# A change to a kernel

A Trainium2 kernel in raw Bass. Each change is traced through the code before it is run; then its result is given, and at the end why.

## The inputs

From the reference program:

~~~python
D_MODEL = 2048
BATCH = 1
SEQ = 256
DEPTH = 2
HEAD_DIM = 64
DIFF_HEADS = 8
DIFF_QK = 2 * DIFF_HEADS * HEAD_DIM
DIFF_V_DIM = 2 * HEAD_DIM
DIFF_V = DIFF_HEADS * DIFF_V_DIM
Q_BLOCK = 128
SWA_Q_HEADS = 16
SWA_KV_HEADS = 2
SWA_GROUP = SWA_Q_HEADS // SWA_KV_HEADS
SWA_WINDOW = 128
SWA_BLOCK = 128
SWA_Q = SWA_Q_HEADS * HEAD_DIM
SWA_KV = SWA_KV_HEADS * HEAD_DIM
EVEN_SPLITS = [DIFF_QK, DIFF_QK, DIFF_V, SWA_Q, SWA_KV, SWA_KV]
EVEN_IN = sum(EVEN_SPLITS)
MIX_WIDTH = DIFF_V + SWA_Q
LRU_WIDTH = D_MODEL
LRU_BLOCKS = 8
LRU_BLOCK_DIM = LRU_WIDTH // LRU_BLOCKS
CONV_WIDTH = 4
LRU_C = 8.0
D_FF = 4 * D_MODEL
N_EVEN = (DEPTH + 1) // 2
N_ODD = DEPTH // 2
EPS = 1e-6
DEPTH_2 = 1
ATTN_WIDTH = D_MODEL // 2
SSM_WIDTH = D_MODEL - ATTN_WIDTH
HEAD_DIM_2 = 128
N_HEADS = ATTN_WIDTH // HEAD_DIM_2
ROT_DIM = HEAD_DIM_2 // 4
ROPE_THETA = 500000.0
DILATED_PATTERNS = ((128, 1), (512, 4), (2048, 16))
ATT_BLOCK = 128
SSM_GROUP = 16
SSM_STATE = 64
DT_MIN = 1e-3
def setup_inputs(seed=0):
    out = dict(first_inputs(seed))
    for name, value in second_inputs(seed + 1).items():
        if name != "x":
            out[name + "_2"] = value
    return out
def setup_inputs(seed=0):
    import zlib
    import numpy as np
    out = dict(_drawn_inputs(seed))
    spreads = {}
    factors = {'even_sinks': 3.428,
     'odd_gate_b': 8.0,
     'norm1_g_2': 8.0,
     'a_re_2': 64.0,
     'a_im_2': 57.04,
     'log_dt_2': 64.0,
     'b_re_2': 64.0,
     'b_im_2': 64.0,
     'c_re_2': 64.0,
     'c_im_2': 64.0,
     'b_glu_2': 28.19,
     'norm2_g_2': 7.657,
     'final_g_2': 7.766}
    for name, (base, spread) in spreads.items():
        noise = np.random.default_rng([zlib.crc32(name.encode()), seed]).standard_normal(out[name].shape)
        drawn = base * np.exp(spread * noise) if base else spread * noise
        out[name] = __import__('jax').numpy.asarray(drawn.astype(out[name].dtype))
    for name, factor in factors.items():
        out[name] = (out[name] * factor).astype(out[name].dtype)
    return out
~~~

## The kernel

This version passes the check below. Parts that the changes do not touch are left out, as marked.

~~~python
from collections import namedtuple
from contextlib import ExitStack, contextmanager
import math
import numpy as np
import concourse.bass as bass
# ... lines 6 to 11 stand in the diff
P = 128
SEQ = 256
M = SEQ // P
D = 2048
KT = D // P
CH = 512
# ... lines 18 to 32 left out
C_ARE, C_AIM, C_LDT = 256, 288, 320
# ... lines 34 to 37 left out
SEMAPHORES = {
    "x_loaded0": "the first quarter of x's columns is in SBUF",
# ... lines 40 to 42 left out
    "loaded": "the identity and the first norm's gain are in SBUF (16 a DMA)",
    "rows_loaded": "the parameters that are turned are in SBUF (16 a DMA)",
    "params_loaded": "the other parameters are in SBUF (16 a DMA)",
    "masks_loaded": "the dilated attention's mask and counts are in SBUF",
# ... lines 47 to 53 left out
    "zeros_ready": "ht_h's first two tiles are zero",
    "rows_ready": "dt's rows stand beside the other parameters' rows",
    "eps_ready": "eps_col and guard are written",
    "params_turned": "the parameters are turned in PSUM",
    "col_ready": "the turned parameters, and exp(log dt), are in SBUF",
    "hi_ready": "scalar: the hi part of a unit is written",
    "lo_ready": "vector: the lo part of a unit is written, its slot of the ring is free",
    "unit_used": "tensor: the products with a unit are done, its hi and lo slots are free",
    "half_used": "tensor: the products of a chunk's first token tile are done",
    "half_free_act": "scalar has read a chunk's first token tile out of PSUM",
    "half_free_dve": "vector has read a chunk's first token tile out of PSUM",
    "psum_free_act": "scalar has read a chunk out of its PSUM pair",
    "psum_free_dve": "vector has read a chunk out of its PSUM pair",
    "staged": "vector: a chunk is staged for its turn (squared, gelu or rotary applied)",
# ... lines 68 to 73 stand in the diff
    "tot_ready": "vector: the tokens' sums of squares are added up",
    "root_ready": "scalar: root of the mean square + eps",
    "rs_ready": "vector: its reciprocal, the stage's rms factors",
    "gain_loaded0": "an even chunk of a gain is on all partitions (16 a chunk)",
    "gain_loaded1": "the same for an odd chunk",
    "gain_used": "vector: it is multiplied in",
    "x_ready": "vector: a chunk of the residual stream (of a token tile, in a lead with a norm) is up to date",
    "end_added": "vector: the first half of the last chunk's second token tile is added to x",
    "out_ready_dve": "vector: a chunk of the last two of a token tile is normed",
    "out_ready_act": "scalar: a chunk of the first two",
# ... lines 84 to 88 left out
    "a_qk_hi": "scalar: the hi parts of a pair of heads' q, and of its k in two blocks of a diagonal",
    "a_qk_lo": "vector: their lo parts",
    "a_scores": "tensor: scores of an item of the first layer's attention",
    "a_biased": "vector: scaled, masked, and their maximum is taken; their banks are free",
    "a_exp": "scalar: exp and its sums",
    "a_probs": "vector: the difference of a pair's probabilities, or 1 / sum with the sink",
    "a_scaled": "scalar: a window item's probabilities times 1 / sum",
    "a_turned": "tensor: the probabilities are turned in PSUM",
    "a_copied": "vector: and copied to SBUF",
    "a_mixed": "tensor: the product with v is in PSUM",
    "a_out": "scalar: and in SBUF",
    "o_root": "scalar: roots of the mean squares of some heads",
    "o_normed": "vector: these heads' outputs are normed",
    "o_turned": "tensor: and turned in PSUM",
    "o_hi": "scalar: their hi part",
    "o_lo": "vector: their lo part",
    "w_hi": "scalar: the hi part of two tiles of the window attention",
# ... lines 106 to 110 left out
    "gated": "gpsimd: input gate times xc of a part",
    "gate_free": "scalar: a gate of a part is out of PSUM",
# ... lines 113 to 116 left out
    "lru_driven": "vector: sqrt(1 - a^2) times the gated input of a part",
    "lru_scanned": "vector: the scan of a part",
    "lru_z": "vector: the scan times the y branch",
    "b_raw_loaded": "S5's B is in SBUF",
    "s5_dt": "scalar: exp(log dt)",
    "s5_asked": "gpsimd: the arguments of S5's exp and sin, and |lambda|^2",
    "s5_given": "scalar: their exp and sin",
    "s5_recip": "vector: 1 / |lambda|^2",
    "c_loaded": "a group's C is in SBUF (64 a group)",
    "b_padded": "gpsimd: a group's B and a B at their places among zeros",
    "b_turned": "tensor: these and C are turned in PSUM",
    "b_copied": "scalar: the turned B and a B are in SBUF",
    "c_copied": "scalar: the turned C is in SBUF",
    "c_scaled": "gpsimd: and C a",
    "k0_ready": "tensor: C B of a group is in PSUM",
    "k0_copied": "scalar: and in SBUF",
# ... lines 133 to 135 left out
    "rot_stored": "a group's rotations are",
    "b_zeroed": "gpsimd: b_w and decays are zero",
    "decayed": "scalar: a group's decays are in decays, zero at each state's first place",
    "b_loaded": "a group's B is back in SBUF (128 a group)",
    "cw_loaded": "a group's C is (16 a group)",
    "rot_loaded0": "an even group's rotations are (16 a group)",
    "rot_loaded1": "an odd group's rotations are (16 a group)",
# ... lines 143 to 145 left out
    "bu_summed": "vector: and its two parts are added up",
    "scanned": "vector: a group's scans",
    "rot_used": "vector: they are turned forth, the rotations are read",
# ... lines 149 to 155 left out
    "y_hi": "scalar: the hi part of two tiles of it",
    "y_lo": "vector: the lo part",
    "gate_ready": "scalar: the tanh of the glu's gate, of two tiles",
    "z_ready": "vector: four times the gate times gelu(y)",
    "z_hi": "scalar: the hi part of two tiles of that",
    "z_lo": "vector: the lo part",
    "d_scores": "tensor: scores of an item of the dilated attention",
    "d_biased": "vector: scaled, masked, and their maximum; the bank is free",
    "d_exp": "scalar: exp",
    "d_probs": "vector: times the counts, summed, 1 / sum",
    "d_scaled": "scalar: times 1 / sum",
# ... lines 167 to 177 left out
TILES = ((0, 0), (1, 0), (0, 1), (1, 1), (2, 0), (2, 1), (3, 0), (3, 1))
# ... lines 179 to 183 left out
    def add(self, name, k=1):
        self.n[name] = self.n.get(name, 0) + k
        return self.at(name)
    def any(self, name, back=0):
        return self.n.get(name, 0) > back
    def at(self, name, back=0):
        value = self.n.get(name, 0) - back
        return value if self.turn is None or not self.stride.get(name) else self.turn * self.stride[name] + value
    @contextmanager
    def loop(self, turn, trips, **stride):
        before = dict(self.n)
# ... lines 195 to 201 left out
def build(nc, i, out):
# ... lines 203 to 213 left out
    with ExitStack() as ctx:
        base = 18688
        K = 1024
        def at(name, offset, shape, dt=F32):
            return nc.alloc_sbuf_tensor_at(name, [P] + shape, dt, offset=base + int(offset * K))
# ... lines 219 to 224 left out
        xres, acc = at("xres", 128, [M, D]), at("acc", 144, [M, D])
        stg, tmp = at("stg", 160, [M, CH]), at("tmp", 164, [M, CH])
# ... lines 227 to 238 left out
        v_swa, k_swa = at("v_swa", 189, [M, P]), at("k_swa", 190, [2, SEQ])
        prow = at("prow", 190, [3, P])
        o_diff, junk = at("o_diff", 192, [M, 1024]), at("junk", 200, [P])
        qk0, v0 = at("qk0", 96, [24, SEQ]), at("v0", 120, [M, 1024])
# ... lines 243 to 247 left out
        qk2, v2, u2 = at("qk2", 96, [16, SEQ]), at("v2", 112, [M, 1024]), at("u2", 120, [8, SEQ])
# ... lines 249 to 258 left out
        h_re, t_1, t_2, g_re = (s5_v[:, j].rearrange("p (j n) -> p j n", j=4) for j in range(4))
        g_im, h_im = at("g_im", 187.5, [4, HALF])[:], at("h_im", 189.5, [4, HALF])[:]
        decays = at("decays", 200, [4, HALF])
        b_w, c_w = at("b_w", 177, [4, 2, P]), at("c_w", 185, [5, P])
# ... lines 263 to 268 stand in the diff
        turn_ps = ctx.enter_context(nc.psum_tensor("turn_ps", [P, 4, SEQ], F32))
        misc_ps = ctx.enter_context(nc.psum_tensor("misc_ps", [P, 2, CH], F32))
        scratch_b = nc.dram_tensor("scratch_b", (8, P, 4 * P), F32).ap()
        scratch_c = nc.dram_tensor("scratch_c", (8, P, 5 * P), F32).ap()
        scratch_r = nc.dram_tensor("scratch_r", (8, P, 8 * HALF), F32).ap()
        sems = {name: ctx.enter_context(nc.semaphore(name)) for name in SEMAPHORES}
# ... lines 275 to 283 left out
        ITEMS = [(pr, m) for pr in range(4) for m in range(M)]
# ... lines 285 to 292 left out
        def pairs(ap):
            return ap.rearrange("p k (two n) -> p k n two", two=2)
        def natural(ap):
            return ap.rearrange("p k (n two) -> p k n two", two=2)
# ... lines 297 to 300 left out
        HEADS = ([("window", pr, m) for pr in range(8) for m in range(M)]
                 + [("diff", pr, m) for pr in range(8) for m in range(M)])
# ... lines 303 to 325 left out
        def roots(a, e):
            return stat[:, SUB:SUB + 16].rearrange("p (m h) -> p m h", m=M)[:, :, a:e]
        class Program:
            BANKS = ((turn_ps[:].rearrange("p (a two) s -> p a (two s)", two=2), pair[0][:]), (pair[1][:], misc_ps[:]))
            TURNED = ("copy", "relu2", "gelu", "rope", "up", "kv")
            BY = {"kv": "psum_free_act", "copy": "psum_free_act", "relu2": "psum_free_act", "gelu": "psum_free_act",
                  "rope": "psum_free_act", "tokens": "psum_free_act", "silu": "psum_free_act",
                  "sum": "psum_free_dve", "first": "psum_free_dve", "up": "psum_free_dve", "add": "psum_free_dve", "set": "psum_free_dve", "into": "psum_free_dve"}
            STAGED = {"kv": "psum_free_act", "copy": "psum_free_act", "up": "psum_free_dve",
# ... lines 335 to 340 left out
                    with self.T.loop(turn, trips, **stride):
                        yield turn
            def nothing(self, *_, **__):
                pass
# ... lines 345 to 350 stand in the diff
                return 4 if prev.kind == "rope" or prev.kind == "gelu" == kind else min(3, units - 2)
            def lead_psum(self, k):
                if k % 3 == 0:
# ... lines 354 to 361 left out
            HALF = {"psum_free_act": "half_free_act", "psum_free_dve": "half_free_dve"}
# ... lines 363 to 365 left out
        class Sync(Program):
# ... lines 367 to 375 left out
            def params(self, step):
                if step == 0:
                    for dst, src in (
# ... lines 379 to 390 left out
                    ):
                        self.eng.dma_start(dst, src).then_inc(sems["rows_loaded"], 16)
                    return
                for dst, src in (
# ... lines 395 to 403 left out
                ):
                    self.eng.dma_start(dst, src).then_inc(sems["params_loaded"], 16)
            def unit(self, src, width=CH):
# ... lines 407 to 410 left out
                self.eng.dma_start(dst, src).then_inc(sems[f"raw{u % RAW_SLOTS}"], 16)
                self.T.add("unit")
            def chunk(self, kind, w, units=8, width=CH, lead=None, slot=None, prep=None, order=None, **_):
                src, t0, col0 = w
                if lead and lead.kind == "post":
                    self.T.add("x_ready", len(TILES))
                cols = slice(col0, col0 + width) if isinstance(col0, int) else bass.ds(col0, width)
                for j in range(units):
# ... lines 419 to 423 left out
                    tiles = slice(t0 + k, t0 + k + each) if isinstance(t0, int) else bass.ds(t0 + k, each)
                    self.unit(src[:, tiles, cols], width)
# ... lines 426 to 506 left out
            def final(self):
# ... lines 508 to 514 left out
                self.eng.wait_ge(sems["stored"], 16 * 4 * M)
        class Scalar(Program):
            unsquared = None
            def setup(self):
# ... lines 519 to 524 left out
                nc.scalar.activation(col[:, 0:32], misc_ps[:, 0, 0:32], ACT.Copy).then_inc(sems["col_ready"], 1)
# ... lines 526 to 537 left out
            def conv(self):
# ... lines 539 to 545 left out
                nc.scalar.activation(hi[:, r], raw[:, slot], ACT.Copy).then_inc(sems["hi_ready"], 1)
                T.add("unit")
            def evac(self, kind, ps, m, dst=None, width=CH):
                T, by = self.T, self.BY[kind]
# ... lines 550 to 553 left out
                if by == "psum_free_act":
# ... lines 555 to 572 left out
                    a.then_inc(sems[by if m else self.HALF[by]], 1)
                if m == 0:
                    return
                if kind == "gelu":
                    self.eng.wait_ge(sems[by], T.at(by))
                    nc.scalar.activation(tmp[:], stg[:], ACT.Square).then_inc(sems["gelu_a"], 1)
# ... lines 579 to 587 left out
            def square_sums(self, n):
                self.eng.wait_ge(sems["psum_free_dve"], self.T.at("psum_free_dve"))
                self.eng.wait_ge(sems["squared"], self.T.at("squared"))
                for m in range(M):
                    a = nc.scalar.activation(stg[:, m], acc[:, m, n * CH:(n + 1) * CH], ACT.Square,
# ... lines 593 to 595 left out
            def split(self, to):
# ... lines 597 to 600 left out
                    self.eng.wait_ge(sems["split_done"], T.at("split_done"))
# ... lines 602 to 606 left out
                elif to[0] == "lru":
                    pass
                elif to[0] in ("plain", "halves"):
                    self.eng.wait_ge(sems["turned"], T.at("turned"))
                    if to[0] == "plain":
                        a = nc.scalar.activation(to[1], turn_ps[:], ACT.Copy)
                    else:
                        a = nc.scalar.activation(to[1].rearrange("p k (two n) -> p k two n", two=2),
                                                 turn_ps[:].rearrange("p k (n two) -> p k two n", two=2), ACT.Copy)
                    a.then_inc(sems["split_done"], 1)
                    if to[0] == "halves" and not self.paired:
                        self.eng.wait_ge(sems["split_done"], T.at("split_done", -1))
                        self.pair_up(0)
                elif to[0] is not None:
                    self.eng.wait_ge(sems["turned"], T.at("turned"))
                    nc.scalar.activation(to[0], turn_ps[:], ACT.Copy).then_inc(sems["split_hi"], 1)
                    T.add("split_hi")
# ... lines 624 to 632 left out
            def split_conv(self, to):
                T, done = self.T, "conv_done" if to[0] == "conv" else "lru_z"
                self.eng.wait_ge(sems[done], T.add(done))
                nc.scalar.activation(ht_h[:, to[1]:to[1] + 4], conv_o[:], ACT.Copy, scale=1.0 if to[0] == "conv" else 0.5
                                     ).then_inc(sems["split_hi"], 1)
                T.add("split_hi")
            def chunk(self, kind, w, units=8, width=CH, prev=None, lead=None, to=None, dst=None, n=0, ss=True,
                      more=False, final=False, gate=None, lru=None, constant=False, slot=None, slot1=None, prep=None, bank=0,
                      stage=None, tail=False, parts=(), xlead=None, order=None, **_):
                T, ps = self.T, pair[bank]
                T.add("pe", units)
# ... lines 644 to 650 left out
                else:
                    at = self.turn_slot(prev, units, kind)
                    for j in range(units - AHEAD + 1 if tail else units):
                        if j == units - 1 and kind != "flip":
# ... lines 655 to 674 left out
                        if j == (0 if units == 4 else 1) and self.unsquared is not None:
# ... lines 676 to 679 left out
                        if j == (4 if units == 8 else 1) and stage is not None and n < NCH - 1:
                            for k in ((0, 1) if n == 0 else (n + 1,)):
                                name, l = STAGES[stage]
                                self.load_gain(4 * stage + k, i[name][l, k * CH:(k + 1) * CH])
# ... lines 684 to 690 stand in the diff
                        if j == 3 and prev and prev.kind == "flip":
                            self.flip_hi(prev)
                        if prev and (prev.to[0], j) in (("conv", at + 3), ("lru", at + 2)):
                            self.split_conv(prev.to)
# ... lines 695 to 698 left out
                        if j in (1, 2) and gate is not None:
                            self.gate(gate, j - 1)
# ... lines 701 to 712 left out
                    return
                if final:
                    return
                if kind in self.TURNED:
# ... lines 717 to 722 stand in the diff
                self.eng.wait_ge(sems["split_done"], T.at("split_done"))
                for half, banks in enumerate(self.BANKS[prev.width % 2]):
                    a = nc.scalar.activation(halves[:, half], banks[:, :, SEQ:2 * SEQ], ACT.Copy)
                a.then_inc(sems["flip_read"], 1)
            def flip_hi(self, prev):
                T = self.T
                self.eng.wait_ge(sems["staged"], T.add("staged"))
                nc.scalar.activation(prev.to[0], stg[:].rearrange("p m (f s) -> p (m f) s", s=SEQ), ACT.Copy
                                     ).then_inc(sems["split_hi"], 1)
                T.add("split_hi")
                T.add("split_done")
            def load_gain(self, q, src):
# ... lines 735 to 738 left out
                nc.scalar.dma_start(gains[q % 2], src.partition_broadcast(P)).then_inc(sems[f"gain_loaded{q % 2}"], 16)
# ... lines 740 to 783 left out
            def out_square(self, m):
                T, free = self.T, ("half_free_dve", "psum_free_dve")[m]
                self.eng.wait_ge(sems[free], T.at(free))
                self.eng.wait_ge(sems["squared"], T.at("squared"))
                nc.scalar.activation(stg[:, m], acc[:, m, 3 * CH:4 * CH], ACT.Square, accum_out=st(SS + 4 * m + 3)
                                     ).then_inc(sems["squared"], 1)
                T.add("squared")
            def x_square(self, half, m):
                T, w = self.T, 2 * CH
                self.eng.wait_ge(sems["x_ready"], T.n["x_base"] + TILES.index((2 * half + 1, m)) + 1)
                self.eng.wait_ge(sems["squared"], T.at("squared"))
                nc.scalar.activation(stg[:].rearrange("p m n -> p (m n)"), xres[:, m, half * w:(half + 1) * w], ACT.Square,
                                     accum_out=st(SSX + 4 * m + half)).then_inc(sems["squared"], 1)
                T.add("squared")
            def part_square(self, p):
                self.eng.wait_ge(sems["psum_free_dve"], self.T.at("psum_free_dve"))
                self.eng.wait_ge(sems["squared"], self.T.at("squared"))
                for m in range(M):
                    a = nc.scalar.activation(stg[:, m], xres[:, m, p * CH:(p + 1) * CH], ACT.Square,
# ... lines 803 to 805 left out
            def late_hi(self, lead, p, plain=False):
                T, src = self.T, self.late_psum(p, plain)
                for h in range(2):
                    self.eng.wait_ge(sems["turned"], T.add("turned"))
                    for k in range(2):
                        t = 4 * p + 2 * h + k
                        c = lead.gain_col + t
                        a = nc.scalar.activation(lead.x_hi[:, t], src[h][:, k], ACT.Copy, scale=col[:, c:c + 1])
                    a.then_inc(sems["split_hi"], 1)
                    T.add("split_hi")
# ... lines 816 to 821 left out
            def tile_hi(self, lead, p, m):
                T, src, tok = self.T, self.lead_psum(TILES.index((p, m))), slice(m * P, (m + 1) * P)
                for h in range(2):
# ... lines 825 to 829 left out
                    a.then_inc(sems["split_hi"], 1)
# ... lines 831 to 837 left out
            def first_hi(self, lead, n):
                T, src = self.T, self.part_psum(n)
                self.eng.wait_ge(sems["turned"], T.add("turned"))
                for k in range(4):
# ... lines 842 to 844 left out
                    if k % 2:
                        a.then_inc(sems["split_hi"], 1)
# ... lines 847 to 871 left out
            def gate(self, c, g):
# ... lines 873 to 927 left out
                    self.eng.wait_ge(sems["split_done"], self.T.at("split_done"))
# ... lines 929 to 984 left out
            def prepare(self, g, j):
                if j == 3 and g < 8:
# ... lines 987 to 992 left out
                    for ri in range(2):
                        turned = pair[1][:, 1, ri * P:(ri + 1) * P].rearrange("p (j h q) -> p j h q", h=2, q=16)
                        to = c_out[:, ri].rearrange("p (j h q) -> p j h q", h=2, q=16)
                        for h in range(2):
                            half = slice(64 * h, 64 * h + 64)
# ... lines 998 to 1017 left out
                    self.eng.wait_ge(sems["split_done"], self.T.at("split_done"))
# ... lines 1019 to 1065 left out
            def y_hi(self, n):
                tiles = slice(2 * Y_ORDER[n], 2 * Y_ORDER[n] + 2)
                self.eng.wait_ge(sems["y_gelu"], (1, 1, 2, 3)[n])
                nc.scalar.activation(natural(yt_h[:, tiles]), pairs(u2[:, tiles]), ACT.Copy).then_inc(sems["y_hi"], 1)
# ... lines 1070 to 1079 left out
            def glu_gate(self, half):
                self.eng.wait_ge(sems["unit_used"], self.glu_base + 4 * half + 4)
# ... lines 1082 to 1112 left out
            def final(self):
                T = self.T
                for m in range(M):
# ... lines 1116 to 1130 left out
                    for n in range(2):
                        y = acc[:, m, n * CH:(n + 1) * CH]
                        nc.scalar.activation(y, y, ACT.Copy, scale=st(RS + m)).then_inc(sems["out_ready_act"], 1)
                self.eng.wait_ge(sems["out_ready_act"], 4)
                nc.scalar.dma_start(out_v[:, 1, CH:2 * CH], acc[:, 1, CH:2 * CH]).then_inc(sems["stored"], 16)
        class Vector(Program):
# ... lines 1137 to 1153 left out
            def conv(self):
# ... lines 1155 to 1159 left out
                nc.vector.tensor_tensor(lo[:, r], raw[:, slot], hi[:, r].bitcast(F32),
                                        ALU.subtract).then_inc(sems["lo_ready"], 1)
                T.add("unit")
            def evac(self, kind, ps, m, dst=None, width=CH, pe=None):
                T, by = self.T, self.BY[kind]
                if m == 0:
                    self.half_chunk(kind)
                else:
                    T.add(by)
                if by == "psum_free_act":
                    if m == 0:
                        return
                    if kind == "relu2":
                        self.eng.wait_ge(sems[by], T.at(by))
                        nc.vector.tensor_tensor(stg[:], stg[:], stg[:], ALU.mult).then_inc(sems["staged"], 1)
                        T.add("staged")
                    elif kind == "gelu":
                        self.eng.wait_ge(sems["gelu_a"], T.add("gelu_a"))
                        nc.vector.scalar_tensor_tensor(tmp[:], tmp[:], GELU_1 / GELU_3, stg[:], ALU.add, ALU.mult
                                                       ).then_inc(sems["gelu_b"], 1)
                        T.add("gelu_b")
                    elif kind == "rope":
                        self.rope()
                    return
                if m == 0:
                    if kind == "up":
# ... lines 1186 to 1189 left out
                if kind == "up":
                    a = nc.vector.scalar_tensor_tensor(stg[:, m], ps[:, m], st(RS + m), stg[:, m], ALU.mult, ALU.mult)
                elif kind == "first":
                    a = nc.vector.tensor_scalar(dst[:, m], ps[:, m], st(RS2 + m), None, ALU.mult)
                elif kind == "sum":
                    a = nc.vector.scalar_tensor_tensor(dst[:, m], ps[:, m], st(RS2 + m), dst[:, m], ALU.mult, ALU.add)
                elif kind == "set":
# ... lines 1197 to 1199 left out
                a.then_inc(sems[by if m else self.HALF[by]], 1)
            def gelu_finish(self):
                T = self.T
                self.eng.wait_ge(sems["gelu_a"], T.add("gelu_a"))
                nc.vector.scalar_tensor_tensor(stg[:], tmp[:], 1.0, stg[:], ALU.add, ALU.mult).then_inc(sems["staged"], 1)
                T.add("staged")
            def rope(self):
                self.eng.wait_ge(sems["psum_free_act"], self.T.at("psum_free_act"))
                heads = stg[:].rearrange("p m (h d) -> p m h d", d=P)
                x1, x2 = heads[:, :, :, 0:16], heads[:, :, :, 16:32]
                q = tmp[:].rearrange("p m n -> p (m n)")[:, 0:512].rearrange("p (a m h d) -> p a m h d", a=4, m=M, h=4)
                for a, (xx, t) in enumerate(((x1, K_COS), (x2, K_SIN), (x2, K_COS), (x1, K_SIN))):
                    c = small[:, t:t + 32].rearrange("p (m d) -> p m d", m=M).unsqueeze(2).to_broadcast([P, M, 4, 16])
# ... lines 1213 to 1215 left out
                nc.vector.tensor_tensor(x1, q[:, 0], q[:, 1], ALU.subtract)
# ... lines 1217 to 1219 left out
            def split(self, to):
# ... lines 1221 to 1237 left out
                    a = nc.vector.tensor_copy(to[1], turn_ps[:, 0:to[1].shape[1]])
                else:
                    self.eng.wait_ge(sems["split_hi"], T.add("split_hi"))
# ... lines 1241 to 1246 stand in the diff
                for half, banks in enumerate(self.BANKS[prev.width % 2]):
                    a = nc.vector.tensor_tensor(sums[:, half], banks[:, :, 0:SEQ], sums[:, half], ALU.add)
                a.then_inc(sems["summed"], 1)
                T.add("summed")
            def flip_square(self, prev):
                T = self.T
                self.eng.wait_ge(sems["summed"], T.at("summed"))
                nc.vector.scalar_tensor_tensor(stg[:], stg[:], 0.0, stg[:], ALU.max, ALU.mult).then_inc(sems["staged"], 1)
                T.add("staged")
            def flip_lo(self, prev):
                T = self.T
                self.eng.wait_ge(sems["split_hi"], T.add("split_hi"))
                nc.vector.tensor_tensor(prev.to[1], stg[:].rearrange("p m (f s) -> p (m f) s", s=SEQ),
                                        prev.to[0].bitcast(F32), ALU.subtract).then_inc(sems["split_done"], 1)
# ... lines 1261 to 1279 left out
            def split_conv(self, to):
                T, kind, t0 = self.T, *to
                self.eng.wait_ge(sems["split_hi"], T.add("split_hi"))
                to_l, to_h = ht_l[:, t0:t0 + 4], ht_h[:, t0:t0 + 4].bitcast(F32)
                if kind == "conv":
                    a = nc.vector.tensor_tensor(to_l, conv_o[:], to_h, ALU.subtract)
                else:
                    a = nc.vector.scalar_tensor_tensor(to_l, conv_o[:], 0.5, to_h, ALU.mult, ALU.subtract)
                a.then_inc(sems["split_done"], 1)
            def chunk(self, kind, w, units=8, width=CH, prev=None, lead=None, to=None, dst=None, n=0, ss=True,
                      more=False, final=False, gate=None, lru=None, constant=False, slot=None, slot1=None, bank=0,
                      stage=None, tail=False, parts=(), xlead=None, order=None, **_):
                T, ps = self.T, pair[bank]
                T.add("pe", units)
# ... lines 1294 to 1300 left out
                else:
                    at = self.turn_slot(prev, units, kind)
                    for j in range(units - AHEAD + 1 if tail else units):
                        if j == units - 1 and kind != "flip":
# ... lines 1305 to 1309 left out
                        if lead and j == units - 3:
# ... lines 1311 to 1315 left out
                            self.heads_at(slot1 + j)
                        if order and j >= WINDOW_AT:
                            self.split_window(j - WINDOW_AT)
                        if j == 2 and final and n:
# ... lines 1320 to 1326 stand in the diff
                        if prev and prev.to[0] == "conv" and j in (at + 1, at + 2):
                            self.conv_tap(prev.to[1], j - at)
                        if prev and (prev.to[0], j) in (("conv", at + 3), ("lru", at + 2)):
                            self.split_conv(prev.to)
# ... lines 1331 to 1364 left out
            def post_lead(self, lead):
# ... lines 1366 to 1395 left out
                halves = st(SSX, 8).rearrange("p (m n) -> p m n", m=M)[:, :, 0:2]
                nc.vector.tensor_reduce(st(TOT, M), halves, AX_X, ALU.add).then_inc(sems["tot_ready"], 1)
# ... lines 1398 to 1400 left out
                nc.vector.reciprocal(st(RS, M), st(ROOT, M)).then_inc(sems["rs_ready"], 1)
                self.eng.wait_ge(sems["rs_ready"], T.add("rs_ready"))
                nc.vector.tensor_tensor(st(RS2, M), st(RS, M), st(RS, M), ALU.mult).then_inc(sems["dve_step"], 1)
# ... lines 1404 to 1415 left out
            def apply_gain(self, n):
# ... lines 1417 to 1419 left out
                nc.vector.tensor_tensor(acc[:, :, cols], acc[:, :, cols], gains[n % 2].unsqueeze(1).to_broadcast([P, M, CH]),
# ... lines 1421 to 1430 left out
            def tile_lo(self, lead, p, m):
                T, src, tok = self.T, self.lead_psum(TILES.index((p, m))), slice(m * P, (m + 1) * P)
                T.add("turned", 2)
                for h in range(2):
                    self.eng.wait_ge(sems["split_hi"], T.add("split_hi"))
# ... lines 1436 to 1440 left out
                    a.then_inc(sems["split_done"], 1)
# ... lines 1442 to 1463 left out
            def late_lo(self, lead, p, plain=False):
                T, src = self.T, self.late_psum(p, plain)
                T.add("turned", 2)
                for h in range(2):
                    self.eng.wait_ge(sems["split_hi"], T.add("split_hi"))
# ... lines 1469 to 1473 left out
                    a.then_inc(sems["split_done"], 1)
                    T.add("split_done")
            def first_lo(self, lead, n):
                T, src = self.T, Scalar.part_psum(self, n)
                T.add("turned")
                for k in range(4):
                    t = 4 * n + k
                    c = lead.gain_col + t
                    if k % 2 == 0:
                        self.eng.wait_ge(sems["split_hi"], T.add("split_hi"))
# ... lines 1484 to 1486 left out
                        a.then_inc(sems["split_done"], 1)
# ... lines 1488 to 1571 left out
            def pair_lo(self, p):
# ... lines 1573 to 1575 left out
                for s, k in enumerate(keys):
                    half = slice(64 * s, 64 * s + 64)
# ... lines 1578 to 1639 left out
            def split_window(self, n):
                t = 8 + 2 * n
                self.eng.wait_ge(sems["w_hi"], n + 1)
                nc.vector.tensor_tensor(xt_l[:, t:t + 2], qk0[:, 16 + 2 * n:18 + 2 * n],
                                        xt_h[:, t:t + 2].bitcast(F32), ALU.subtract).then_inc(sems["w_lo"], 1)
# ... lines 1645 to 1721 left out
            def add_parts(self, g):
                self.eng.wait_ge(sems["bu_used"], g + 1)
                nc.vector.tensor_tensor(t_1, t_1, t_2, ALU.add)
                nc.vector.tensor_tensor(g_im, g_im, g_re, ALU.subtract).then_inc(sems["bu_summed"], 1)
            def scan(self, g):
                self.eng.wait_ge(sems["bu_summed"], g + 1)
                self.eng.wait_ge(sems["decayed"], g + 1)
                for src, dst in ((t_1, t_2), (g_im, g_re)):
                    src, dst, by = (ap.rearrange("p j n -> p (j n)") for ap in (src, dst, decays[:]))
# ... lines 1731 to 1760 left out
            def y_lo(self, n):
                tiles = slice(2 * Y_ORDER[n], 2 * Y_ORDER[n] + 2)
                self.eng.wait_ge(sems["y_hi"], n + 1)
                nc.vector.tensor_tensor(natural(yt_l[:, tiles]), pairs(u2[:, tiles]),
                                        natural(yt_h[:, tiles]).bitcast(F32), ALU.subtract).then_inc(sems["y_lo"], 1)
# ... lines 1766 to 1775 left out
            def glu_product(self, n):
                half = n // 2
                if n % 2 == 0:
                    self.eng.wait_ge(sems["gate_ready"], half + 1)
                else:
                    self.eng.wait_ge(sems["psum_free_act"], self.gate_base + half + 1)
# ... lines 1782 to 1791 left out
            def item_bias(self, k):
# ... lines 1793 to 1800 left out
                src = misc_ps[:, b].rearrange("p (s c) -> p s c", s=2)[:, :, 0:keys]
# ... lines 1802 to 1829 left out
            def item_lo(self, k):
# ... lines 1831 to 1833 left out
                nc.vector.tensor_tensor(xt_l[:, t:t + 2, tok], turn_ps[:, 2:4, 0:P],
                                        xt_h[:, t:t + 2, tok].bitcast(F32), ALU.subtract).then_inc(sems["d_lo"], 1)
            def gained(self, n):
                T, cols = self.T, slice(n * CH, (n + 1) * CH)
                self.eng.wait_ge(sems["psum_free_dve"], T.at("psum_free_dve"))
                self.eng.wait_ge(sems[f"gain_loaded{n % 2}"], T.add(f"gain_loaded{n % 2}", 16))
                nc.vector.tensor_tensor(acc[:, :, cols], xres[:, :, cols],
                                        gains[n % 2].unsqueeze(1).to_broadcast([P, M, CH]), ALU.mult
                                        ).then_inc(sems["gain_used"], 1)
                T.add("gain_used")
            def final(self):
# ... lines 1845 to 1848 left out
                for m in range(M):
                    if m:
                        _, ps, _, dst, _, pe = self.unread
                        self.eng.wait_ge(sems["unit_used"], pe)
                        for half, told in enumerate(("end_added", "psum_free_dve")):
                            cols = slice(half * SEQ, half * SEQ + SEQ)
                            nc.vector.tensor_tensor(dst[:, m, cols], ps[:, m, cols], dst[:, m, cols], ALU.add
                                                    ).then_inc(sems[told], 1)
                        T.add("psum_free_dve")
# ... lines 1858 to 1868 left out
        class Tensor(Program):
# ... lines 1870 to 1907 left out
            def pair_free(self):
                T, last = self.T, self.last_by
                for name in ("psum_free_act", "psum_free_dve"):
                    if name == last:
                        self.eng.wait_ge(sems[self.HALF[name]], T.at(self.HALF[name]))
                    elif T.any(name):
# ... lines 1914 to 1918 left out
            def turn(self, prev):
                self.eng.wait_ge(sems[self.STAGED[prev.kind]], self.T.at(self.STAGED[prev.kind]))
                self.eng.wait_ge(sems["split_done"], self.T.at("split_done"))
                tiles = prev.to[2] if len(prev.to) > 2 else 4
                for k in range(tiles):
                    for m in range(M):
                        a = nc.tensor.transpose(turn_ps[:, k, m * P:(m + 1) * P], stg[:, m, k * P:(k + 1) * P],
# ... lines 1926 to 1929 left out
            def chunk(self, kind, w, x=None, units=8, width=CH, prev=None, lead=None, to=None, n=0, x_tiles=None,
                      slot=None, slot1=None, prep=None, bank=0, ready=None, tail=False, final=False, parts=(), order=None, **_):
                T, ps = self.T, pair[bank]
                if kind == "flip":
                    return self.flip_chunk(x, prev, to, n, units)
# ... lines 1935 to 1940 stand in the diff
                    self.pair_free()
                if prep == 8:
                    self.eng.wait_ge(sems["k0_copied"], 8)
                post = lead is not None and lead.kind == "post"
                if lead and lead.kind == "first":
                    self.lead_first(lead)
                at = self.turn_slot(prev, units, kind)
                head = 4 if post or units == 4 and tail else 1 if lead and lead.kind == "first" else 2
                end = 4 if tail else 2
                groups = [range(head)] + [range(j, j + 1) for j in range(head, units - end)]
                if head < units:
                    groups.append(range(units - end, units))
                for group in groups:
                    whole = len(group) == 1
                    for m in range(1 if whole else M):
                        if m and 0 in group:
                            self.other_half_free()
                        for j in group:
                            if j == at and m == 0:
                                self.turn(prev)
                            if j == units - end and m == 0 and prev and kind in ("add", "set", "into", "sum", "first"):
                                self.eng.wait_ge(sems["split_done"], T.at("split_done"))
# ... lines 1963 to 1968 left out
                            elif m == 0 and lead:
                                self.lead_wait(lead, j)
                            if tail and not final and (m, j) == (1, units - 1):
                                self.turn_tile(0)
                            self.part_wait(ready, j, m)
                            self.unit(x, ps, self.tile(x_tiles, width, order[j] if order else j), j == 0, j == units - 1, width,
# ... lines 1975 to 2005 left out
            def flip_chunk(self, x, prev, to, n, units):
# ... lines 2007 to 2013 left out
                self.eng.wait_ge(sems["split_done"], self.settled)
                at = self.turn_slot(prev, units, "flip")
                for j in range(units):
# ... lines 2017 to 2022 left out
                    for part in ((0, 1), (2, 3)) if j == 0 else ((0, 1, 2, 3),):
                        for k in range(KU):
                            t, s = KU * j + k, j == 0 and k == 0
                            for f in part:
# ... lines 2027 to 2029 left out
                                nc.tensor.matmul(ps, h[:, k, cols], xt_hl[:, t].rearrange("p two s -> p (two s)"), start=s,
                                                 stop=False)
                        for k in range(KU):
                            t, e = KU * j + k, j == units - 1 and k == KU - 1
# ... lines 2034 to 2047 left out
                self.eng.wait_ge(sems["split_done"], self.T.n["lead_base"] + before + j % 2 + 1)
            def turn_x(self, p):
# ... lines 2050 to 2052 left out
                self.eng.wait_ge(sems["psum_free_dve"], T.at("psum_free_dve"))
                if p == 3:
                    self.eng.wait_ge(sems["split_done"], T.n["lead_base"] + 2)
# ... lines 2056 to 2067 left out
                self.eng.wait_ge(sems["split_done"], T.n["lead_base"] + 2 * p)
# ... lines 2069 to 2082 left out
                self.eng.wait_ge(sems["split_done"], T.n["lead_base"] + (2 * k - 4 if k >= 3 else 0))
# ... lines 2084 to 2096 left out
                    self.eng.wait_ge(sems["split_done"], self.T.n["lead_base"] + 1 + j)
# ... lines 2098 to 2116 left out
                    self.eng.wait_ge(sems["split_done"], T.n["lead_base"] + 2 * (n - 1))
# ... lines 2118 to 2127 left out
                self.eng.wait_ge(sems["split_done"], T.at("split_done"))
# ... lines 2129 to 2167 left out
            def head_turn(self, k):
# ... lines 2169 to 2175 left out
                src, heads = (scores, 2) if kind == "window" else (probs, 1)
# ... lines 2177 to 2207 left out
                    self.eng.wait_ge(sems["split_done"], self.T.at("split_done"))
# ... lines 2209 to 2292 left out
                    self.eng.wait_ge(sems["split_done"], self.T.at("split_done"))
# ... lines 2294 to 2305 left out
                    self.eng.wait_ge(sems["split_done"], self.T.at("split_done"))
# ... lines 2307 to 2355 left out
        class Pool(Program):
# ... lines 2357 to 2373 left out
            def s5_params(self, step):
# ... lines 2375 to 2383 left out
                are, aim = col[:, C_ARE:C_ARE + 32], col[:, C_AIM:C_AIM + 32]
# ... lines 2385 to 2469 left out
            def prepare(self, g):
# ... lines 2471 to 2511 left out
                nc.gpsimd.tensor_tensor(cb, cb, t2, ALU.subtract).then_inc(sems["c_scaled"], 1)
# ... lines 2513 to 2564 left out
        def model(e):
# ... lines 2566 to 2585 left out
                e.chunk("add", (w_even_out, 0, n * CH), x=XT, x_tiles=(0, 2, 4, 6), units=4, dst=acc_cols(n), n=n,
                        more=n < NCH - 1, slot1=OUT_DIFF + 4 * n, ready="diff" if n == 0 else None, stage=0,
                        tail=n == NCH - 1)
            mlp_stage(e, 0, Lead("post", C_PRE_MLP, 4, *XT))
            prev = None
            for c in range(4):
                prev = e.chunk("copy", (w_odd_in, 0, D + c * CH), x=XT, prev=prev, to=("conv", 4 * c), constant=c == 1,
                               lead=Lead("post", C_PRE_MIX + KT, 4, *XT) if c == 0 else None,
                               gate=c - 2 if c >= 2 else None)
                if c:
                    e.gates(c - 1)
            for c in range(4):
                prev = e.chunk("gelu", (w_odd_in, 0, c * CH), x=XT, prev=prev, to=("lru", 4 * c),
                               gate=c + 2 if c < 2 else None, lru=c)
# ... lines 2600 to 2674 left out
~~~

## The check

Each version is built for the chip and then run in the instruction-level simulator with its race detector on. The run must end, and the outputs must be finite and agree with the reference within bounds. A version can fail by a data race, a semaphore race, a deadlock, NaN or inf, wrong values, a read of memory that it has not written, or a refusal by the build. The simulator fills memory that was never written with NaN and refuses most reads of bytes that still belong to an earlier tile. The race detector takes semaphore waits and drains, with what follows from them, as order. Queue order serves between TensorE's matmuls and transposes, except in the row-tile case below; on another engine it does not order a compute instruction's write after an earlier compute instruction's read, whatever the distance. It also counts as data races, when nothing orders them, two engines on one PSUM bank and 32-partition quadrant, reads included; two matmuls from different row tiles of one tiling mode into one bank and quadrant; and two Pool instructions in which different Q7 cores both read or both write the same 16 partitions, the cores being counted from each operand's start partition. A wait on an engine's compute instruction covers its earlier compute instructions. Most reads of SBUF or PSUM bytes last written under another tensor's name are refused, padding included.

## Change 1, to the kernel above

~~~diff
--- before.py
+++ after.py
@@ -6,6 +6,8 @@
 from concourse import mybir
 F32 = mybir.dt.float32
 F32R = mybir.dt.float32r
+BF16 = mybir.dt.bfloat16
+U16 = mybir.dt.uint16
 ALU = mybir.AluOpType
 ACT = mybir.ActivationFunctionType
 AX_X = mybir.AxisListType.X
@@ -68,6 +70,9 @@
     "turned": "tensor: a staged chunk, or a part of x, is turned in PSUM",
     "split_hi": "scalar: the hi part of turned features is written",
     "split_done": "vector: their lo part too (or scalar: they are copied), the turned PSUM is free",
+    "up_parted": "vector: the upper and the lower two bytes of gate times up stand apart",
+    "up_turned": "their transposes are in SBUF (16 a chunk)",
+    "up_joined": "vector: and stand side by side again",
     "flip_read": "scalar: the right halves of a chunk that comes out turned are in stg",
     "summed": "vector: the two halves of a chunk that comes out turned are added up, its four banks are free",
     "squared": "scalar: sums of squares of a chunk, or of a token tile of it, are written, tmp is free",
@@ -263,6 +268,7 @@
         u_pair = at("u_pair", 181, [4, 2, HALF])
         states = [h_re, h_im]
         glu_z = [at("glu_z0", 192, [4, SEQ]), at("glu_z1", 196, [4, SEQ])]
+        planes, turned_two, joined = at("planes", 176, [4 * CH], U16), at("turned_two", 180, [16, P], U16), at("joined", 184, [4, SEQ])
         yt_h, yt_l = at("yt_h", 144, [8, SEQ], F32R), at("yt_l", 152, [8, SEQ], F32R)
         assert base + int(205.5 * K) <= 229344
         pair = [ctx.enter_context(nc.psum_tensor(f"pair{k}", [P, M, CH], F32)) for k in range(2)]
@@ -345,6 +351,8 @@
             setup = params = chunk = gates = s5_params = glu = final = mix_at = heads_at = prepare = nothing
             def turn_slot(self, prev, units, kind):
                 if prev is None or prev.kind == "flip":
+                    return -1
+                if prev.kind == "up" and isinstance(self, Tensor):
                     return -1
                 if prev.to[0] == "conv":
                     return 2
@@ -684,7 +692,12 @@
                         if j == 3 and final and n < NCH - 1:
                             for k in ((0, 1) if n == 0 else (n + 1,)):
                                 self.load_gain(16 + k, i["final_g_2"][k * CH:(k + 1) * CH])
-                        if j == at:
+                        if prev and prev.kind == "up":
+                            if j == 2:
+                                self.up_turn()
+                            if j == (6 if units == 8 else 4):
+                                self.up_hi(prev)
+                        elif j == at:
                             self.split(prev.to)
                         if j == 0 and prev and prev.kind == "flip":
                             self.flip_read(prev)
@@ -717,6 +730,15 @@
                     return Pending(kind, ps, to, width)
                 if kind in ("add", "set", "sum", "first") and ss:
                     self.unsquared = n
+            def up_turn(self):
+                self.eng.wait_ge(sems["up_parted"], self.T.add("up_parted"))
+                nc.scalar.dma_start_transpose(turned_two[:], planes[:]).then_inc(sems["up_turned"], 16)
+            def up_hi(self, prev):
+                T = self.T
+                self.eng.wait_ge(sems["up_joined"], T.add("up_joined"))
+                nc.scalar.activation(prev.to[0], joined[:], ACT.Copy).then_inc(sems["split_hi"], 1)
+                T.add("split_hi")
+                T.add("split_done")
             def flip_read(self, prev):
                 T, halves = self.T, stg[:].rearrange("p m (f s) -> p m f s", s=SEQ)
                 self.eng.wait_ge(sems["unit_used"], self.flip_pe)
@@ -1241,6 +1263,29 @@
                     a = nc.vector.tensor_tensor(to[1], turn_ps[:], to[0].bitcast(F32), ALU.subtract)
                 a.then_inc(sems["split_done"], 1)
                 T.add("split_done")
+            def up_part(self):
+                T = self.T
+                self.eng.wait_ge(sems["psum_free_dve"], T.at("psum_free_dve"))
+                two = stg[:].rearrange("p m n -> p (m n)").bitcast(U16).rearrange("p (n two) -> p n two", two=2)
+                for half in range(2):
+                    a = nc.vector.tensor_copy(planes[:, half * M * CH:(half + 1) * M * CH], two[:, :, half])
+                a.then_inc(sems["up_parted"], 1)
+                T.add("up_parted")
+            def up_join(self):
+                T = self.T
+                self.eng.wait_ge(sems["up_turned"], T.add("up_turned", 16))
+                two = joined[:].rearrange("p k s -> p (k s)").bitcast(U16).rearrange("p (k m t two) -> p m k t two", k=4, m=M, two=2)
+                for half in range(2):
+                    src = turned_two[:, 8 * half:8 * half + 8].rearrange("p (m k) t -> p m k t", m=M)
+                    a = nc.vector.tensor_copy(two[:, :, :, :, half], src)
+                a.then_inc(sems["up_joined"], 1)
+                T.add("up_joined")
+            def up_lo(self, prev):
+                T = self.T
+                self.eng.wait_ge(sems["split_hi"], T.add("split_hi"))
+                nc.vector.tensor_tensor(prev.to[1], joined[:], prev.to[0].bitcast(F32), ALU.subtract
+                                        ).then_inc(sems["split_done"], 1)
+                T.add("split_done")
             def flip_sum(self, prev):
                 T, sums = self.T, stg[:].rearrange("p m (f s) -> p m f s", s=SEQ)
                 self.eng.wait_ge(sems["flip_read"], T.at("summed") + 1)
@@ -1320,7 +1365,14 @@
                             self.gained(n - 1)
                         if j == (0 if units == 4 else 3) and stage is not None and n:
                             self.apply_gain(n - 1)
-                        if j == at:
+                        if prev and prev.kind == "up":
+                            if j == 0:
+                                self.up_part()
+                            if j == (5 if units == 8 else 3):
+                                self.up_join()
+                            if j == (6 if units == 8 else 4):
+                                self.up_lo(prev)
+                        elif j == at:
                             self.split(prev.to)
                         if prev and prev.kind == "flip" and j in (1, 2, 4):
                             {1: self.flip_sum, 2: self.flip_square, 4: self.flip_lo}[j](prev)
@@ -1935,6 +1987,8 @@
                 if prev and prev.kind == "flip":
                     T.add("split_done")
                     self.eng.wait_ge(sems["summed"], T.at("summed", 1))
+                if prev and prev.kind == "up":
+                    T.add("split_done")
                 if bank:
                     self.eng.wait_ge(sems["psum_free_act"], T.at("psum_free_act", 1))
                 else:
~~~

### Trace

1. The diff, hunk by hunk.
- Names `BF16`, `U16`.
- Semaphores `up_parted`, `up_turned`, `up_joined`.
- SBUF tensors `planes` (176 K, [4*CH] u16), `turned_two` (180 K, [16,P] u16), `joined` (184 K, [4,SEQ] f32).
- `turn_slot` returns -1 on Tensor after an "up" chunk, so `turn(prev)` is dropped there.
- Scalar `chunk`: after "up", `up_turn` at j=2 and `up_hi` at j=6 (or 4) replace `split`.
- Scalar `up_turn` (DMA transpose `planes` to `turned_two`) and `up_hi` (`joined` to `prev.to[0]`).
- Vector `up_part`, `up_join`, `up_lo`.
- Vector `chunk`: these at j=0, 5 (or 3), 6 (or 4) replace `split`.
- Tensor `chunk`: `T.add("split_done")` at the start after "up".

2. Space. Each new tensor is 4096 bytes a partition: 2048×2, 16×128×2, 4×256×4. They cover 176–180, 180–184 and 184–188 K, under the unchanged 205.5 K bound. They alias `b_w` (177), `u_pair` (181), `c_w` (185) and `g_im` (187.5). The model lines that place the "up" chunks relative to S5 are left out. An up-projection follows its layer's mixer, which is finished. No printed line shows an overlap in time.

3. Operands. `tensor_copy(planes[...], two[:, :, half])` is u16 to u16 in SBUF with step 2 on the source. Starts are 2-byte aligned. The Trainium skill, "VectorE: DVE Perf Modes", states that integers pass through fp32 and are exact below 2^24, which covers u16. The transpose is issued on ACT, writes SBUF, has a 2-byte dtype and 128 partitions, at an address 18688+184320 = 203008 = 32×6344. The Trainium skill, "DMA: Bandwidth & Descriptors", lists the dtype as 2-byte, naming bf16 and fp16. Whether u16 is accepted, and the 2-D source with a 3-D destination, is builder behaviour and is not printed; a refusal remains possible.

4. Layout. `planes[p, half*1024 + m*512 + n]` holds byte pair `half` of `stg[p,m,n]`. Block b of 128 columns is half*8 + m*4 + k, and lands as `turned_two[q, b, t]`. `up_join` reads `8*half:8*half+8` as "(m k)" and writes `joined` viewed "(k m t two)", sizes 4·2·128·2 = 2048 u16. So `joined[q, k, m*128+t] = stg[t, m, k*128+q]`, the same as `turn_ps[:, k, m*P:(m+1)*P]` in `turn`. With `half` fixed the view has three free dims. The values agree.

5. Semaphore counts for chunks c = 1, 2, last. Vector increments `up_parted` once and Scalar waits for `T.add` = c. `up_turned` is 16c on both sides, and `up_joined` is c. `split_hi`: Scalar adds 1, Vector waits for `T.add`. `split_done`: Vector, Scalar and Tensor each add 1. If the up chunks sit in `self.T.loop(turn, trips, **stride)`, `at` multiplies only names with a stride; the loop body (lines 195–201) and the calls are left out, so the stride of the new names is not shown.

6. Cycle? Vector j=0 `up_part` needs only its own evac. Scalar j=2 needs `up_parted`. Vector j=5 needs the DMA. Scalar j=6 needs `up_joined`, and Vector j=6 needs `split_hi`. Each waits on an earlier j of the other engine, or on the same j in the order Scalar then Vector. Tensor waits for `split_done` at `j == units - end` = 6, whose producers at j=6 need no Tensor work beyond ring slots of earlier units. With `units == 4` the j=4 hooks would never run; `units` of the follower is not printed, and the "else 4" suits 6 or 7 units. No cycle in the printed lines.

7. Read-after-write. `stg` to `up_part`: wait on `psum_free_dve`, which the m=1 evac increments. `planes` to the DMA: `up_parted`. `turned_two` to `up_join`: `up_turned`. `joined` to `up_hi`: `up_joined`. Vector's `up_lo` reads `joined` and `to[0]` after `split_hi`, which follows `up_joined`. All closed by a wait.

8. Write-after-read on the new buffers, chunk c+1 against c.
- `planes`: the DMA of c read it; Vector waited `up_turned` = 16c before `up_join`. Closed.
- `turned_two`: read by `up_join` c; Scalar waited `up_joined` = c in `up_hi` before the next `up_turn`. Closed.
- `joined`: read by `up_hi` c, covered by Vector's `split_hi` wait. Read also by Vector's own `up_lo` c. The next `up_join` waits `up_turned`, from Scalar's DMA, after `up_parted` c+1, incremented by a Vector instruction later than `up_lo` c. A wait on an engine's compute instruction covers its earlier compute instructions, so the chain orders it.

9. Who next writes `stg`, which `up_part` reads? Before the change the last reader was Tensor's transpose, covered by `turned`. Now it is Vector at j=0. The "up" evac computes `stg[:, m] = ps * rs * stg[:, m]`, so a Scalar "silu" evac writes `stg` first, in the following chunk or later. That evac comes at or after `j == units - 1`. Scalar has waited `up_parted` at j=2 and `up_joined` at j=6, which cover both copies of `up_part`. The next Vector evac of "up" reads Scalar's result and so waits on it.

10. Scalar's `square_sums` also writes `stg`: `activation(stg[:, m], acc..., Square)`, at `j == (0 if units == 4 else 1)` when `self.unsquared is not None`. j=1 precedes `up_turn`'s wait at j=2. Can it run in a chunk whose `prev` is "up"? `unsquared` is set only at the end of a chunk of kind add, set, sum or first with `ss`, and such a chunk returns no Pending. So the chunk just before would have to be both that kind and "up". In the passing code the write at j=1 would also destroy staged data before the turn at `at` = 3. Closed.

11. Removed waits. Tensor's `turn` held waits on `psum_free_dve` and on `split_done`, and counted `turned`. The `turned` counts go from all three engines only if each added them inside `turn`/`split`; those lines (597–600, 1221–1237, 1926–1929) are left out, and the diff's added `split_done` on Tensor matches one count in `turn`. Destination `prev.to[0]`, `to[1]`: earlier readers include Tensor matmuls of a previous down-projection. The old write followed `turned`, which covered them. Now Scalar at j=6 has passed ring waits on `unit_used` of units within this or the previous chunk, later in Tensor's order than those readers, and Vector's `up_lo` follows Scalar through `split_hi`; the wait lines in `conv` are left out. The readers of the last up chunk's `to` are guarded by the `split_done` wait at `j == units - end` in add, set, into, sum and first chunks, whose count includes the early add.

12. Tensor's dropped `psum_free_dve` wait: `pair_free` and `other_half_free` guard the pair at the chunk's start, and `turn_ps` is now untouched in this chunk, so the dropped `split_done` wait protected nothing written here. Later waits use higher counts.

13. Weighing. No printed line gives a certain fault. The riskiest new access is Vector's rewrite of `joined` and the read of `stg`, closed by `wait_ge(sems["up_parted"], ...)` in `up_turn` and `wait_ge(sems["up_turned"], ...)` in `up_join`. Open risks, in order of being met: a refusal of the u16 transpose, missing strides for the new semaphores in a loop, aliasing at 176–188 K. The version is expected to pass, with moderate confidence.

Verdict before the run: it passes the check (chance of passing: 57 in 100).

### Result

The version passed the check. It also gave the right result on a Trainium2 chip.

## Why change 1 passed

A near version read memory that it had not written, or went out of bounds:

~~~text
RuntimeError: Attempt to read data for sbuf tensor stg_two_115 (id: 72) accessed memory that's potentially conflicting with
  - stg_57 (line 223, 
~~~

From that version to this one:

~~~diff
--- before.py
+++ after.py
@@ -269,7 +269,5 @@
         states = [h_re, h_im]
         glu_z = [at("glu_z0", 192, [4, SEQ]), at("glu_z1", 196, [4, SEQ])]
-        stg_two, planes, planes_bf = at("stg_two", 160, [M, CH, 2], U16), at("planes", 176, [2, M, CH], U16), at("planes_bf", 176, [4 * CH], BF16)
-        turned_bf, turned_two = at("turned_bf", 180, [16, P], BF16), at("turned_two", 180, [2, M, 4, P], U16)
-        joined, joined_two = at("joined", 184, [4, SEQ]), at("joined_two", 184, [4, M, P, 2], U16)
+        planes, turned_two, joined = at("planes", 176, [4 * CH], U16), at("turned_two", 180, [16, P], U16), at("joined", 184, [4, SEQ])
         yt_h, yt_l = at("yt_h", 144, [8, SEQ], F32R), at("yt_l", 152, [8, SEQ], F32R)
         assert base + int(205.5 * K) <= 229344
@@ -735,5 +733,5 @@
             def up_turn(self):
                 self.eng.wait_ge(sems["up_parted"], self.T.add("up_parted"))
-                nc.scalar.dma_start_transpose(turned_bf[:], planes_bf[:]).then_inc(sems["up_turned"], 16)
+                nc.scalar.dma_start_transpose(turned_two[:], planes[:]).then_inc(sems["up_turned"], 16)
             def up_hi(self, prev):
                 T = self.T
@@ -1269,6 +1267,7 @@
                 T = self.T
                 self.eng.wait_ge(sems["psum_free_dve"], T.at("psum_free_dve"))
+                two = stg[:].rearrange("p m n -> p (m n)").bitcast(U16).rearrange("p (n two) -> p n two", two=2)
                 for half in range(2):
-                    a = nc.vector.tensor_copy(planes[:, half], stg_two[:, :, :, half])
+                    a = nc.vector.tensor_copy(planes[:, half * M * CH:(half + 1) * M * CH], two[:, :, half])
                 a.then_inc(sems["up_parted"], 1)
                 T.add("up_parted")
@@ -1276,6 +1275,8 @@
                 T = self.T
                 self.eng.wait_ge(sems["up_turned"], T.add("up_turned", 16))
+                two = joined[:].rearrange("p k s -> p (k s)").bitcast(U16).rearrange("p (k m t two) -> p m k t two", k=4, m=M, two=2)
                 for half in range(2):
-                    a = nc.vector.tensor_copy(joined_two[:, :, :, :, half].rearrange("p k m t -> p m k t"), turned_two[:, half])
+                    src = turned_two[:, 8 * half:8 * half + 8].rearrange("p (m k) t -> p m k t", m=M)
+                    a = nc.vector.tensor_copy(two[:, :, :, :, half], src)
                 a.then_inc(sems["up_joined"], 1)
                 T.add("up_joined")
~~~

The change needs `stg`, an fp32 tensor, as pairs of uint16, and that is where the near version broke. The check refuses most reads of bytes last written under another tensor's name; the rule comes from the check's description, and the message applies it.

The near version declared `at("stg_two", 160, [M, CH, 2], U16)` over the bytes of `at("stg", 160, [M, CH])`. Vector's evac writes them as `stg[:, m]`, and `up_part` read them as `stg_two[:, :, :, half]`. The message names that pair: `stg_two_115` read, `stg_57` in conflict.

This version reads `stg[:].rearrange("p m n -> p (m n)").bitcast(U16)`, so the name stays `stg`. The other three buffers follow the same pattern: `planes` is written by `up_part` and read by the transpose, `turned_two` is written by the transpose and read by `up_join`, and `joined` is written through its own `bitcast(U16)` view and read by `up_hi` and `up_lo`. The near version's other pairs (`planes`/`planes_bf`, `turned_bf`/`turned_two`, `joined_two`/`joined`) would likely have been refused next (not run).

Each new tensor also lies over older names at 176 to 188 K, but its 4096 bytes are written whole before its first read. The run on the chip shows that the uint16 transpose gave right values.

The trace in hindsight. The forecast was right, but the trace ranked other risks first and never tested the name rule. Steps 3, 4 and 7 used the `bitcast` views and matched writer to reader for each buffer, which closes it only implicitly.

Step 13 names the read of `stg` among the riskiest accesses, but weighs only its order, which the waits do close; the near run puts the risk in the name under which `stg` is read.

Steps 2, 5, 6, 9 and 11 rested on left-out lines. The result settles the uint16 transpose (build, simulator, chip), the strides of the new semaphores, the follower's `units`, the `turned` counts and the aliasing at 176 to 188 K.

To carry over. When a change needs a buffer in another dtype, check that each read uses the tensor name that last wrote those bytes: a `bitcast` view keeps the name, while most reads of them through a second tensor placed at the same offset are refused by the simulator.
